# A change to a kernel

A Trainium2 kernel in raw Bass. Each change is traced through the code before it is run; then its result is given, and at the end why.

## The inputs

From the reference program:

~~~python
D_MODEL = 1024
BATCH = 1
SEQ = 256
DEPTH = 2
N_A_LAYERS = DEPTH // 2
N_B_LAYERS = DEPTH - N_A_LAYERS
NSA_HEADS = 16
NSA_KV_HEADS = 4
NSA_GROUP = NSA_HEADS // NSA_KV_HEADS
HEAD_DIM = 64
CMP_BLOCK = 32
CMP_STRIDE = 16
SEL_BLOCK = 64
SEL_TOP_N = 16
WINDOW = 512
PHI_HIDDEN = 256
NSA_Q_W = NSA_HEADS * HEAD_DIM
NSA_KV_W = NSA_KV_HEADS * HEAD_DIM
NSA_IN_W = NSA_Q_W + 6 * NSA_KV_W + 3 * NSA_HEADS
DIFF_HEADS = 8
DIFF_QK_DIM = 64
DIFF_V_DIM = 128
DIFF_Q_W = DIFF_HEADS * 2 * DIFF_QK_DIM
DIFF_V_W = DIFF_HEADS * DIFF_V_DIM
ROT_DIM = HEAD_DIM // 4
ROPE_THETA = 500000.0
FFN_DIM = 2752
CONV_WIDTH = 3
Q_BLOCK = 128
EPS = 1e-6
NEG = -1e30
FORCE = 1e4
kernel_name = "yoco_nsa_diffattn_convglu_trunk"
_drawn_inputs = setup_inputs
def setup_inputs(seed: int = 0) -> dict:
    key = jax.random.key(seed)
    ks = jax.random.split(key, 24)
    f32 = jnp.float32
    def nrm(k, shape, fan):
        return jax.random.normal(k, shape, f32) * (fan ** -0.5)
    def gain(k, shape):
        return 1.0 + 0.02 * jax.random.normal(k, shape, f32)
    NA, NB = N_A_LAYERS, N_B_LAYERS
    return {
        "x": jax.random.normal(ks[0], (BATCH, SEQ, D_MODEL), f32),
        "attn_norm_g": gain(ks[1], (DEPTH, D_MODEL)),
        "ffn_norm_g": gain(ks[2], (DEPTH, D_MODEL)),
        "nsa_w_in": nrm(ks[3], (NA, D_MODEL, NSA_IN_W), D_MODEL),
        "nsa_w_out": nrm(ks[4], (NA, NSA_Q_W, D_MODEL), NSA_Q_W),
        "nsa_phi_pe": 0.1 * jax.random.normal(ks[5], (NA, 2, CMP_BLOCK, HEAD_DIM), f32),
        "nsa_phi_w1": nrm(ks[6], (NA, 2, CMP_BLOCK * HEAD_DIM, PHI_HIDDEN), CMP_BLOCK * HEAD_DIM),
        "nsa_phi_b1": 0.02 * jax.random.normal(ks[7], (NA, 2, PHI_HIDDEN), f32),
        "nsa_phi_w2": nrm(ks[8], (NA, 2, PHI_HIDDEN, HEAD_DIM), PHI_HIDDEN),
        "kv_norm_g": gain(ks[9], (D_MODEL,)),
        "kv_w": nrm(ks[10], (D_MODEL, DIFF_Q_W + DIFF_V_W), D_MODEL),
        "diff_w_q": nrm(ks[11], (NB, D_MODEL, DIFF_Q_W), D_MODEL),
        "diff_lambda": 0.1 * jax.random.normal(ks[12], (NB, 4, DIFF_QK_DIM), f32),
        "diff_subln_g": gain(ks[13], (NB, DIFF_V_DIM)),
        "diff_w_out": nrm(ks[14], (NB, DIFF_V_W, D_MODEL), DIFF_V_W),
        "ffn_w_in": nrm(ks[15], (DEPTH, D_MODEL, 2 * FFN_DIM), D_MODEL),
        "ffn_conv_w": nrm(ks[16], (DEPTH, CONV_WIDTH, 2 * FFN_DIM), CONV_WIDTH),
        "ffn_conv_b": 0.02 * jax.random.normal(ks[17], (DEPTH, 2 * FFN_DIM), f32),
        "ffn_w_out": nrm(ks[18], (DEPTH, FFN_DIM, D_MODEL), FFN_DIM),
        "final_norm_g": gain(ks[19], (D_MODEL,)),
    }
def setup_inputs(seed=0):
    import zlib
    import numpy as np
    out = dict(_drawn_inputs(seed))
    spreads = {}
    factors = {'attn_norm_g': 3.997,
     'nsa_phi_b1': 5.357,
     'kv_norm_g': 4.29,
     'diff_subln_g': 22.225,
     'final_norm_g': 8.031,
     'ffn_norm_g': 2.855,
     'ffn_conv_b': 3.061}
    for name, (base, spread) in spreads.items():
        noise = np.random.default_rng([zlib.crc32(name.encode()), seed]).standard_normal(out[name].shape)
        drawn = base * np.exp(spread * noise) if base else spread * noise
        out[name] = jnp.asarray(drawn.astype(out[name].dtype))
    for name, factor in factors.items():
        out[name] = (out[name] * factor).astype(out[name].dtype)
    return out
~~~

## The kernel

This version passes the check below. Parts that the changes do not touch are left out, as marked.

~~~python
import math
from contextlib import ExitStack
import numpy as np
import concourse.bass as bass
from concourse import mybir
F32 = mybir.dt.float32
F32R = mybir.dt.float32r
BF16 = mybir.dt.bfloat16
I32 = mybir.dt.int32
ALU = mybir.AluOpType
ACT = mybir.ActivationFunctionType
AX = mybir.AxisListType
P = 128
D, S = 1024, 256
TT = S // P
KT = D // P
HEADS, KVH, GROUP, HD = 16, 4, 4, 64
CMP_BLOCK, CMP_STRIDE = 32, 16
NCMP = S // CMP_STRIDE - 1
CP = NCMP + 1
PHI = 256
DH, DV = 8, 128
# ... lines 23 to 30 left out
KV_W = KVH * HD
# ... lines 32 to 35 left out
W = 2048
NPRM = 8
OW = D + NPRM
C_A, N_A = 0, 2 * NG
C_WO, N_WO = C_A + N_A, 4
C_F0 = C_WO + N_WO
C_KV, N_KV = C_F0 + NJ, 8
C_DQ, N_DQ = C_KV + N_KV, 4
# ... lines 44 to 50 stand in the diff
O_W2 = O_PE + 2 * CP
O_RM = O_W2 + 2 * 2 * P
O_LAM = O_RM + 8
O_COS = O_LAM + 4 * HD
O_SIN = O_COS + TT * ROT
# ... lines 56 to 59 left out
def width_of(s):
    return 4 * GROUPS[s // 2][1] if s < N_A else W
def stage_of(s):
    return s if s < C_WO else s + N_PHI
# ... lines 64 to 68 left out
in_hi in_lo in_used out_hi out_lo out_used conv_params
# ... lines 70 to 82 left out
def build(nc, a_x, a_cols, a_ident, a_identb, a_mask, a_groups, a_phi, a_wo, a_ffn_in, a_ffn_out, a_kv, a_dq, a_do, a_final, a_out):
    with ExitStack() as ctx:
        def sb(name, shape, dt=F32):
            return ctx.enter_context(nc.sbuf_tensor(name, shape, dt))
        sem = {n: ctx.enter_context(nc.semaphore(n)) for n in SEMS}
        stage_full = [sem["stage0_full"], sem["stage1_full"]]
# ... lines 89 to 94 left out
        stage = sb("stage", [P, 2, W])
        stage_out = sb("stage_out", [P, 2, OW])
        win_hi = sb("win_hi", [P, 2, W], F32R)
        win_lo = sb("win_lo", [P, 2, W], F32R)
# ... lines 99 to 110 left out
        tokA = sb("tokA", [P, TT, 16, HD])
        tokB = sb("tokB", [P, TT, 16, HD])
        vals = sb("vals", [P, TT, 1024])
        arena = sb("arena", [P, 6144])
# ... lines 115 to 119 left out
        psO = ctx.enter_context(nc.psum_tensor("psO", [P, 2, 512], F32))
        free_banks = [psT[:, 0], psT[:, 1], psO[:, 0], psO[:, 1]]
        kvc = arena[:, 0:1024].rearrange("p (t c) -> p t c", t=TT)
        k_tok = arena[:, 1024:2048].rearrange("p (t h d) -> p t h d", t=TT, d=HD)
        pairs = arena[:, 2048:3072].rearrange("p (v h u) -> p v h u", v=2, h=KVH)
        blocks = arena[:, 3072:5120].rearrange("p (v m h i) -> p v m h i", v=2, m=CP, h=KVH)
        kcT = arena[:, 5120:5120 + 2 * KVH * CP].rearrange("p (e g c) -> p e g c", e=2, g=KVH)
        probs = arena[:, 0:2048].rearrange("p (s h t k) -> p s h t k", s=2, h=2, t=2)
        pT = arena[:, 2048:6144].rearrange("p (s t h q) -> p s t h q", s=2, t=4, h=4)
        aT = arena[:, 2048:3072].rearrange("p (s h b q) -> p s h b q", s=2, h=2, b=2)
        conv = arena[:, 0:1024].rearrange("p (s g q) -> p s g q", s=2, g=2)
        silu = arena[:, 1024:1536].rearrange("p (s q) -> p s q", s=2)
        prod = arena[:, 1536:2048].rearrange("p (s q) -> p s q", s=2)
        squares = arena[:, 2048:4096].rearrange("p (t c) -> p t c", t=TT)
        tokA_flat = tokA[:, :, :, :].rearrange("p t h d -> p (t h d)")
        tokB_flat = tokB[:, :, :, :].rearrange("p t h d -> p (t h d)")
        cmp_s = tokA_flat[:, 0:512].rearrange("p (t h c) -> p t h c", t=TT, h=HEADS)
        cmp_p = tokA_flat[:, 512:1024].rearrange("p (t h c) -> p t h c", t=TT, h=HEADS)
        cmp_pT = tokA_flat[:, 1024:1536].rearrange("p (t b q) -> p t b q", t=TT, b=2)
        hid = tokA_flat[:, 0:512].rearrange("p (v f) -> p v f", v=2)[0:64]
        hid_a = tokA_flat[:, 512:1024].rearrange("p (v f) -> p v f", v=2)[0:64]
        hid_b = tokA_flat[:, 1024:1536].rearrange("p (v f) -> p v f", v=2)[0:64]
        hidT = tokA_flat[:, 1536:1664].rearrange("p (t c) -> p t c", t=2)
        hidTv = tokA_flat[:, 512:1536].rearrange("p (t g r c) -> p t g r c", t=2, g=KVH, r=8)
        vcmp = tokB_flat.rearrange("p (h d) -> p h d", h=HEADS)
        xs = tokB_flat.rearrange("p (t c) -> p t c", t=TT)
        o_tok = tokB_flat.rearrange("p (t h d) -> p t h d", t=TT, h=DH)
        final_g = tokA_flat[:, 0:D]
        vals_nsa = vals[:, :, :].rearrange("p t (y g u d) -> p t y g u d", y=2, g=KVH, u=2)
        ssq = stat[:, 0:TT]
        ms = stat[:, 2:2 + TT]
        rstd = stat[:, 4:4 + TT]
# ... lines 152 to 154 left out
        den = stat[:, 136:200].rearrange("p (u c) -> p u c", c=4)
        rec = stat[:, 200:264].rearrange("p (u c) -> p u c", c=4)
        fac = stat[:, 264:328].rearrange("p (u c) -> p u c", c=4)
# ... lines 158 to 164 left out
        neg_lam = stat[:, 556:557]
# ... lines 166 to 173 left out
        rowmask = cols[:, O_RM:O_LAM]
# ... lines 175 to 177 left out
        block = ctx.enter_context(nc.Block())
        @block.sync
        def _(sp):
# ... lines 181 to 184 left out
            def load(n, dst, src, prev_s, prev_phi):
                if prev_s is not None:
                    sp.wait_ge(sem["in_lo"], prev_s + 1)
                if prev_phi is not None:
                    sp.wait_ge(sem["phi_used"], prev_phi + 1)
                sp.dma_start(dst, src).then_inc(stage_full[n % 2], 16)
# ... lines 191 to 207 left out
            def load_ffn(layer, first):
# ... lines 209 to 214 left out
                with sp.Fori(f0, f0 + NJ - 3, 2) as n:
                    for b in range(2):
                        sp.wait_ge(sem["in_lo"], n + (first - f0 + b + 1))
                        sp.dma_start(stage[:, b, :], ffn_in[2 + b:][n]).then_inc(stage_full[b], 16)
# ... lines 219 to 235 left out
        def _(pe_):
# ... lines 237 to 241 left out
            def wait_chunk(s):
                pe_.wait_ge(sem["in_hi"], 2 * (s + 1))
                pe_.wait_ge(sem["in_lo"], s + 1)
# ... lines 245 to 253 left out
            def project(s0, h_hi, h_lo, out, width, k_tiles, h_waits=None, between=None):
                for half in range(2):
# ... lines 256 to 267 left out
                    last.then_inc(sem["in_used"], 1)
                    if half == 0 and between is not None:
                        between()
            def out_project(s0, h_hi, h_lo, h_waits, per_chunk, between=None):
                for c in range(4):
# ... lines 273 to 276 left out
                    for t in range(TT):
                        for k in range(2):
                            kk = 2 * c + k
                            for n in range(2):
                                cs = slice(k * D + n * 512, k * D + n * 512 + 512)
# ... lines 282 to 285 left out
                    last.then_inc(sem["in_used"], 1)
                    if between is not None:
                        between(c)
            def ffn(layer, first):
                f0 = layer * NJ
                def up(j, b, h_waits=None):
                    slot = (first + b) % 2
                    pe_.wait_ge(sem["in_hi"], 2 * j + 2 * (first + 1))
                    pe_.wait_ge(sem["in_lo"], j + (first + 1))
                    for g in range(2):
                        for k in range(KT):
# ... lines 297 to 299 left out
                            cs = slice(k * 2 * P + g * P, k * 2 * P + g * P + P)
# ... lines 301 to 306 left out
                    last.then_inc(sem["in_used"], 1)
# ... lines 308 to 380 left out
            def nsa_scores(u):
                g, t, m2 = UNITS[u]
                m, nk = 2 * g + m2, (t + 1) * P
# ... lines 384 to 386 left out
                else:
                    pe_.wait_ge(sem["smax"], u - 1)
                    pe_.wait_ge(sem["probs"], 4 * (u - 1))
# ... lines 390 to 425 left out
            def cmp_scores(t):
                for m in range(KT):
                    last = mm(psO[:, m // 4, (m % 4) * P:(m % 4 + 1) * P], qT[:, m, t * P:(t + 1) * P],
                              kcT.rearrange("p e g c -> p (e g c)"), start=True, stop=True)
                last.then_inc(sem["cmp_scores"], 1)
# ... lines 431 to 433 left out
            for v in range(2):
                for half in range(2):
                    i = 2 * v + half
                    pe_.wait_ge(stage_full[i % 2], 16 * ((N_A + i) // 2 + 1))
                    for m in range(8):
                        mg = 8 * half + m
                        last = mm(psO[0:64, 0, v * PHI:(v + 1) * PHI], blocks[:, v, mg, :, :].rearrange("p h i -> p (h i)"),
                                  stage[:, i % 2, m * PHI:(m + 1) * PHI], start=mg == 0, stop=mg == CP - 1)
# ... lines 442 to 447 left out
            for v in range(2):
                for c in range(2):
                    last = pe_.transpose(psO[:, 1, (2 * v + c) * 64:(2 * v + c + 1) * 64], hid[:, v, c * P:(c + 1) * P], ident[0:64, 0:64])
            last.then_inc(sem["hidT_bank"], 1)
            pe_.wait_ge(sem["hidT_ready"], 1)
# ... lines 453 to 458 stand in the diff
                    last = mm(psO[:, 1, g * P:(g + 1) * P],
# ... lines 460 to 474 stand in the diff
                                                 cmp_p[:, t, 8 * b:8 * b + 8, :].rearrange("p h c -> p (h c)"), ident[:, :])
# ... lines 476 to 483 stand in the diff
            for y in range(2):
                nsa_pv(len(UNITS) // 2 - 1, y)
            out_project(C_WO, hB_hi, hB_lo, 0, 2 * TT)
            def wait_scaled(n):
                def f(b):
# ... lines 489 to 525 left out
            def diff_scores(u):
                hp, t = u // TT, u % TT
                nk = (t + 1) * P
# ... lines 529 to 531 left out
                for e in range(2):
                    h = 2 * hp + e
                    bank = psA[:, 2 * (u % 2) + e, :].rearrange("p (c k) -> p c k", c=2)
                    for c in range(2):
                        mm(bank[:, c, 0:nk], qrT[:, h, t * P:(t + 1) * P], keysT[:, c, h * S:h * S + nk], start=True, stop=False)
                        last = mm(bank[:, c, t * P:nk], identb[:, :], cmask[:, :], start=False, stop=True)
                last.then_inc(sem["dscores"], 1)
            def diff_transpose(u):
                hp, t = u // TT, u % TT
                pe_.wait_ge(sem["dmixed"], 2 * (u + 1))
                if u >= 2:
                    pe_.wait_ge(sem["dT_ready"], u - 1)
                for e in range(2):
                    for b in range(t + 1):
                        last = pe_.transpose(psT[:, u % 2, (e * 2 + b) * P:(e * 2 + b + 1) * P], probs[:, u % 2, e, 0, b * P:(b + 1) * P], ident[:, :])
                last.then_inc(sem["dT_bank"], 1)
            def diff_pv(u):
# ... lines 549 to 555 stand in the diff
                        last = mm(psO[:, u % 2, e * DV:(e + 1) * DV], aT[:, u % 2, e, b, :], vals[:, b, h * DV:(h + 1) * DV],
                                  start=b == 0, stop=b == t)
                last.then_inc(sem["do_bank"], 1)
            ND = DH // 2 * TT
            diff_scores(0)
            diff_scores(1)
            for u in range(ND):
                diff_transpose(u)
                if u + 2 < ND:
# ... lines 565 to 567 left out
            diff_pv(ND - 1)
            def heads_T(b):
                pe_.wait_ge(sem["sub_scaled"], b + 1)
                for kk in range(2):
                    for t in range(TT):
                        last = pe_.transpose(free_banks[b][:, (kk * TT + t) * P:(kk * TT + t + 1) * P], o_tok[:, t, 2 * b + kk, :], ident[:, :])
                last.then_inc(sem["oT2_bank"], 1)
            def next_heads(c):
                if c < 2:
                    heads_T(c + 2)
            heads_T(0)
            heads_T(1)
# ... lines 580 to 585 stand in the diff
                n, w = stage_of(s), width_of(s)
                act.wait_ge(stage_full[n % 2], 16 * (n // 2 + 1))
                if s >= 2:
                    act.wait_ge(sem["in_used"], s - 1)
                for h in halves:
                    cs = slice(h * w // 2, (h + 1) * w // 2)
                    act.activation(win_hi[:, s % 2, cs], stage[:, n % 2, cs], ACT.Copy).then_inc(sem["in_hi"], 1)
            def h_hi(dst, off, inst, lo_done=0):
                for k in range(KT):
# ... lines 595 to 598 left out
                    act.activation(dst[:, k, :], free_banks[k // 2][:, (k % 2) * S:(k % 2 + 1) * S], ACT.Copy,
                                   scale=gain(off, k)).then_inc(sem["xT_hi"], 1)
# ... lines 601 to 604 left out
            def normalise(n, wait_x):
                norm(n, wait_x)
                act.wait_ge(sem["rstd"], n + 1)
                for t in range(TT):
                    act.activation(xs[:, t, D // 2:D], x[:, t, D // 2:D], ACT.Copy, scale=rstd[:, t:t + 1]).then_inc(sem["scaled_act"], 1)
# ... lines 610 to 615 left out
            def ffn(layer, first, normalise):
                f0 = layer * NJ
                def split_in(j, b, h):
                    slot = (first + b) % 2
                    if h == 0:
                        act.wait_ge(stage_full[slot], 8 * j + (16 * (stage_of(first + b) // 2 + 1) - 8 * b))
                        act.wait_ge(sem["in_used"], j + (first - 1))
                    act.activation(win_hi[:, slot, h * W // 2:(h + 1) * W // 2], stage[:, slot, h * W // 2:(h + 1) * W // 2],
                                   ACT.Copy).then_inc(sem["in_hi"], 1)
                def split_out(j, b, wait=True):
# ... lines 626 to 628 left out
                    act.activation(wout_hi[:, b, :], stage_out[:, b, 0:D], ACT.Copy).then_inc(sem["out_hi"], 1)
                def step(j, b, split_next=True, split_wout=True, late=False):
# ... lines 631 to 633 left out
                    for g in range(2):
                        if g == 1:
                            act.wait_ge(sem["in_used"], j + (first + 1))
                        act.activation(conv[:, b, g, :], (psT, psO)[g][:, b, 0:S], ACT.Identity,
                                       bias=prm[:, b, 4 * g + 3:4 * g + 4], scale=prm[:, b, 4 * g + 2:4 * g + 3]).then_inc(sem["conv0"], 1)
# ... lines 639 to 647 left out
                    act.activation(act_hi[:, b, :], prod[:, b, :], ACT.Copy).then_inc(sem["a_hi"], 1)
# ... lines 649 to 672 left out
            for c in range(N_A):
                if c % 2 and c < N_A - 1:
# ... lines 675 to 678 left out
                    act.wait_ge(sem["in_used"], c + 1)
                    for t in range(TT):
# ... lines 681 to 684 left out
                        if kind == "q":
                            nh, h0 = Q_HEADS[g], Q_HEAD0[g]
                            if g == 3:
                                act.activation(gz[:, t, :], bank[:, nh * HD:width], ACT.Copy, scale=r).then_inc(sem["gate_z"], 1)
# ... lines 689 to 693 left out
                    if g == 3:
                        act.wait_ge(sem["gate_z"], 2)
                        act.activation(gz, gz, ACT.Exp, scale=-1.0).then_inc(sem["gate_e"], 1)
                if c + 2 < N_A:
                    split(c + 2)
                if c == 3:
                    for v in range(2):
                        act.wait_ge(sem["pair_T"], v + 1)
                        for r in range(2):
                            act.activation(pairs[r * 64:r * 64 + 64, v, 0:KVH:2, :].rearrange("p h (t u) -> p h t u", t=TT),
                                           psT[0:64, v, :].rearrange("p (h t r u) -> p r h t u", h=2, t=TT, r=2)[:, r],
                                           ACT.Copy).then_inc(sem["pair_act"], 1)
                if c in (9, 10):
                    for i in range(4 * (c - 9), 4 * (c - 9) + 4, 2):
                        act.wait_ge(sem["qT_bank"], i + 1)
                        act.activation(qT[:, i:i + 2, :].rearrange("p m q -> p (m q)"), free_banks[i % 4], ACT.Copy).then_inc(sem["qT_act"], 1)
            act.wait_ge(sem["zero"], 3)
            for pr in range(2):
                act.wait_ge(sem["kT_bank"], pr + 1)
                for e in range(2):
                    act.activation(keysT[e * 64:e * 64 + 64, e, 2 * pr * 512:(2 * pr + 1) * 512], psT[0:64, pr, :],
                                   ACT.Copy).then_inc(sem["kT_act"], 1)
            act.wait_ge(sem["in_used"], N_A)
            act.activation(vals_nsa[:, 1, :, :, :, :].rearrange("p y g u d -> p (y g) u d"),
                           psA[:, 3, :].rearrange("p (h d) -> p h d", d=HD).unsqueeze(2).to_broadcast([P, 8, 2, HD]),
                           ACT.Copy, scale=rstd[:, 1:2]).then_inc(sem["proj_act"], 1)
            def exps(u, t, pre, waits_free):
                nk = (t + 1) * P
                act.wait_ge(sem[pre + "negmax"], u + 1)
                waits_free(u)
                for e in range(2):
                    for y in range(2):
                        act.activation(probs[:, u % 2, e, y, 0:nk], psA[:, 2 * (u % 2) + e, y * S:y * S + nk], ACT.Exp,
                                       bias=nmx[:, u, 2 * e + y:2 * e + y + 1], scale=SCALE,
                                       accum_out=den[:, u, 2 * e + y:2 * e + y + 1]).then_inc(sem[pre + "probs"], 1)
            def free_nsa(u):
                if u >= 2:
                    act.wait_ge(sem["pT_bank"], u - 1)
            NU = KVH * TT * 2
            def nsa_rest(u):
                g, t, m2 = u // 4, (u // 2) % 2, u % 2
                nb = t + 1
                act.wait_ge(sem["pT_bank"], u + 1)
                if u >= 4 and m2 == 0:
                    act.wait_ge(sem["oT_bank"], u // 2 - 1)
                act.activation(pT[:, (u // 2) % 2, 0:2 * nb, 2 * m2, :], psT[:, 0, 0:2 * nb * P].rearrange("p (i q) -> p i q", q=P),
                               ACT.Copy).then_inc(sem["pT_act"], 1)
            def oT_hi(w):
                g, t = w // TT, w % TT
                act.wait_ge(sem["oT_bank"], w + 1)
                for e in range(2):
                    act.activation(hB_hi[e * 64:e * 64 + 64, 2 * g:2 * g + 2, t * P:(t + 1) * P],
                                   psO[e * 64:e * 64 + 64, w % 2, :].rearrange("p (m e q) -> p e m q", m=2, e=2)[:, e],
# ... lines 747 to 756 stand in the diff
                           psO[:, 1, 128:256].rearrange("p (x c) -> p x c", c=CP).unsqueeze(2).to_broadcast([P, 2 * KVH, 8, CP]),
                           ACT.Copy, scale=0.5).then_inc(sem["hidT_ready"], 1)
            act.wait_ge(sem["kcmp_bank"], 1)
# ... lines 760 to 766 stand in the diff
            for u in range(2, NU):
                nsa_rest(u)
                if u == 3:
                    act.wait_ge(sem["cmpT_bank"], 1)
# ... lines 771 to 778 stand in the diff
            split(C_WO + 2)
            split(C_WO + 3)
            ffn(0, C_F0, lambda: normalise(1, x_new(0)))
            h_hi(hA_hi, O_KG, 2)
            norm(2, x_new(1))
            h_hi(hB_hi, O_AG + KT, 2, 2 * KT)
            act.wait_ge(sem["rstd"], 3)
            for c in range(12):
                g = c // 2
                if c % 2:
                    act.wait_ge(sem["in_used"], C_KV + c + 1)
                    for t in range(TT):
                        bank = psA[:, 2 * (g % 2) + t, :]
                        r = rstd[:, t:t + 1]
                        if g in (0, 1, 4, 5):
                            dst = tokA if g < 2 else tokB
                            last = act.activation(dst[:, t, 8 * (g % 2):8 * (g % 2) + 8, :], bank.rearrange("p (h d) -> p h d", d=HD),
                                                  ACT.Copy, scale=r)
                        elif t == 1:
                            last = act.activation(vals[:, t, (g - 2) * 512:(g - 1) * 512], bank, ACT.Copy, scale=r)
                    last.then_inc(sem["proj_act"], 1)
                if c == 7:
                    for i in range(4):
                        act.wait_ge(sem["dk_bank"], i + 1)
                        act.activation(keysT[0:64, 0, i * 512:(i + 1) * 512], free_banks[i][0:64, :], ACT.Copy).then_inc(sem["dk_act"], 1)
                split(C_KV + c + 2)
            for i in range(0, 4):
                act.wait_ge(sem["dq_bank"], i + 1)
                act.activation(qrT[:, 2 * i:2 * i + 2, :].rearrange("p m q -> p (m q)"), free_banks[i], ACT.Copy).then_inc(sem["dq_done"], 1)
            act.wait_ge(sem["lam_sum"], 2)
            act.activation(lame, lam2, ACT.Exp).then_inc(sem["lam_exp"], 1)
            def free_diff(u):
                if u >= 2:
                    act.wait_ge(sem["dT_bank"], u - 1)
# ... lines 813 to 821 stand in the diff
            exps(1, 1, "d", free_diff)
            for u in range(ND):
                if u + 2 < ND:
                    exps(u + 2, u % TT, "d", free_diff)
                if u >= 2:
                    head_squares(u - 2)
            head_squares(ND - 2)
            head_squares(ND - 1)
            for b in range(4):
                if b == 3:
                    split(C_DO + 2)
                act.wait_ge(sem["oT2_bank"], b + 1)
                act.activation(hB_hi[:, 2 * b:2 * b + 2, :].rearrange("p m q -> p (m q)"), free_banks[b], ACT.Copy,
                               scale=gain(O_SG, 0)).then_inc(sem["oT_hi"], 1)
            split(C_DO + 3)
            ffn(1, C_F1, lambda: normalise(3, x_new(2)))
            norm(4, x_new(3))
        @block.vector
        def _(dve):
            sub = ALU.subtract
            def split(s, halves=(0, 1)):
                n, w = stage_of(s), width_of(s)
                for h in halves:
                    cs = slice(h * w // 2, (h + 1) * w // 2)
                    dve.wait_ge(sem["in_hi"], 2 * s + h + 1)
                    last = dve.tensor_tensor(win_lo[:, s % 2, cs], stage[:, n % 2, cs], win_hi[:, s % 2, cs].bitcast(F32), sub)
                if 1 in halves:
                    last.then_inc(sem["in_lo"], 1)
# ... lines 850 to 852 left out
            def h_lo(dst, src_hi, off, inst):
                for k in range(KT):
                    n_hi[0] += 1
                    dve.wait_ge(sem["xT_hi"], n_hi[0] + n_hi[0] % 2)
                    dve.scalar_tensor_tensor(dst[:, k, :], free_banks[k // 2][:, (k % 2) * S:(k % 2 + 1) * S], gain(off, k),
                                             src_hi[:, k, :].bitcast(F32), ALU.mult, sub).then_inc(sem["xT_lo"], 1)
            def rsqrt(m, t, out, out_sem):
# ... lines 860 to 862 left out
                dve.tensor_scalar(out.bitcast(I32), m.bitcast(I32), -0.5, float(0x5F3759DF), ALU.mult, ALU.add).then_inc(sem["newton"], 1)
                for it in range(3):
                    newton_done()
                    dve.scalar_tensor_tensor(t, out, -0.5, out, ALU.mult, ALU.mult).then_inc(sem["newton"], 1)
                    newton_done()
                    dve.tensor_tensor(t, t, m, ALU.mult).then_inc(sem["newton"], 1)
                    newton_done()
                    dve.scalar_tensor_tensor(out, t, 1.5, out, ALU.add, ALU.mult).then_inc(sem["newton" if it < 2 else out_sem], 1)
            def norm(n):
                dve.wait_ge(sem["square"], TT * (n + 1))
                dve.tensor_scalar(ms, ssq, 1.0 / D, EPS, ALU.mult, ALU.add).then_inc(sem["mean_sq"], 1)
# ... lines 874 to 877 left out
            def rope(src, dst, nh):
# ... lines 879 to 882 left out
                dve.tensor_tensor(t1, src[:, :, :, 0:ROT], c, ALU.mult).then_inc(sem["rope_t1"], 1)
                for a in range(2):
                    sn = sinv[:, :, a * half:(a + 1) * half].unsqueeze(2).to_broadcast([P, TT, nh, half])
                    dve.tensor_tensor(t2[:, :, :, a * half:(a + 1) * half], src[:, :, :, (1 - a) * half:(2 - a) * half], sn,
                                      ALU.mult).then_inc(sem["rope_t2"], 1)
                dve.wait_ge(sem["rope_t1"], n_rope[0])
                dve.wait_ge(sem["rope_t2"], 2 * n_rope[0])
                dve.tensor_tensor(dst[:, :, :, 0:ROT], t1, t2, ALU.add).then_inc(sem["rope_done"], 1)
                dve.wait_ge(sem["rope_done"], n_rope[0])
            def add_y(done, count):
                n_y[0] += 1
                for t in range(TT):
# ... lines 895 to 898 left out
                    dve.tensor_tensor(x[:, t, :], psA[:, 2 * t:2 * t + 2, :].rearrange("p n c -> p (n c)"), x[:, t, :], ALU.add).then_inc(sem["x_new"], 1)
            def normalise(n, chunks):
                add_y("in_used", chunks)
                norm(n)
                for t in range(TT):
                    dve.tensor_scalar(xs[:, t, 0:D // 2], x[:, t, 0:D // 2], rstd[:, t:t + 1], None, ALU.mult).then_inc(sem["scaled_dve"], 1)
            def ffn(layer, first, normalise):
                f0 = layer * NJ
                def split_in(j, b, h):
                    slot = (first + b) % 2
                    dve.wait_ge(sem["in_hi"], 2 * j + (2 * first + h + 1))
                    cs = slice(h * W // 2, (h + 1) * W // 2)
                    last = dve.tensor_tensor(win_lo[:, slot, cs], stage[:, slot, cs], win_hi[:, slot, cs].bitcast(F32), sub)
                    if h == 1:
                        last.then_inc(sem["in_lo"], 1)
# ... lines 914 to 917 left out
                def tap(j, b, g, k, wait, done):
                    wait()
                    dve.scalar_tensor_tensor(conv[:, b, g, k:S], (psT, psO)[g][:, b, 0:S - k], prm[:, b, 4 * g + 2 - k:4 * g + 3 - k],
                                             conv[:, b, g, k:S], ALU.mult, ALU.add).then_inc(sem[done], 1)
                def step(j, b, split_next=True, split_wout=True):
# ... lines 923 to 930 left out
                    dve.tensor_tensor(prod[:, b, :], silu[:, b, :], conv[:, b, 1, :], ALU.mult).then_inc(sem["prod"], 1)
# ... lines 932 to 958 left out
            for c in range(N_A):
                g = c // 2
                kind, width = GROUPS[g]
                if c % 2 and kind != "v":
                    dve.wait_ge(sem["in_used"], c + 1)
# ... lines 964 to 993 left out
                if c == 7:
                    dve.wait_ge(sem["gate_e"], 1)
                    dve.tensor_scalar(gz, gz, 1.0, None, ALU.add).then_inc(sem["gate_e1"], 1)
# ... lines 997 to 1007 left out
            dve.wait_ge(sem["in_used"], N_A)
            dve.tensor_scalar(vals_nsa[:, 0, :, :, :, :].rearrange("p y g u d -> p (y g) u d"),
                              psA[:, 2, :].rearrange("p (h d) -> p h d", d=HD).unsqueeze(2).to_broadcast([P, 8, 2, HD]),
                              rstd[:, 0:1], None, ALU.mult).then_inc(sem["proj_dve"], 1)
            lam_in = cols[:, O_LAM:O_COS].rearrange("p (a b d) -> p a b d", a=2, b=2)
            dve.tensor_tensor(rope_t[:, 0, :, 0:4, :].rearrange("p a h r -> p a (h r)"), lam_in[:, :, 0, :], lam_in[:, :, 1, :], ALU.mult).then_inc(sem["lam_prod"], 1)
            dve.wait_ge(sem["lam_prod"], 1)
            dve.tensor_reduce(lam2, rope_t[:, 0, :, 0:4, :].rearrange("p a h r -> p a (h r)"), AX.X, ALU.add).then_inc(sem["lam_sum"], 2)
            def maxima(u, t, pre):
                nk = (t + 1) * P
                dve.wait_ge(sem[pre + "scores"], u + 1)
                dve.tensor_reduce(mx[:, u, :], psA[:, 2 * (u % 2):2 * (u % 2) + 2, :].rearrange("p e (y k) -> p (e y) k", y=2)[:, :, 0:nk],
                                  AX.X, ALU.max).then_inc(sem[pre + "smax"], 1)
                dve.wait_ge(sem[pre + "smax"], u + 1)
                dve.tensor_scalar(nmx[:, u, :], mx[:, u, :], -SCALE, None, ALU.mult).then_inc(sem[pre + "negmax"], 1)
            def reciprocals(u, pre):
                dve.wait_ge(sem[pre + "probs"], 4 * (u + 1))
                dve.reciprocal(rec[:, u, :], den[:, u, :]).then_inc(sem[pre + "recip"], 1)
# ... lines 1026 to 1036 left out
            def scale_probs(u):
                g, t, m2 = u // 4, (u // 2) % 2, u % 2
                reciprocals(u, "")
                h0 = 2 * (2 * g + m2)
                dve.tensor_tensor(fac[:, u, :].rearrange("p (e y) -> p e y", e=2), rec[:, u, :].rearrange("p (e y) -> p e y", e=2),
                                  gates[:, t, h0:h0 + 2, 1:3], ALU.mult).then_inc(sem["factor"], 1)
                dve.wait_ge(sem["factor"], u + 1)
                for e in range(2):
                    for y in range(2):
                        pr_ = probs[:, u % 2, e, y, 0:(t + 1) * P]
                        dve.tensor_scalar(pr_, pr_, fac[:, u, 2 * e + y:2 * e + y + 1], None, ALU.mult).then_inc(sem["scaled_p"], 1)
            def copy_pT(u):
                m2, nb = u % 2, (u // 2) % 2 + 1
                dve.wait_ge(sem["pT_bank"], u + 1)
                if u >= 4 and m2 == 0:
                    dve.wait_ge(sem["oT_bank"], u // 2 - 1)
                dve.tensor_copy(pT[:, (u // 2) % 2, 0:2 * nb, 2 * m2 + 1, :], psT[:, 1, 0:2 * nb * P].rearrange("p (i q) -> p i q", q=P)).then_inc(sem["pT_dve"], 1)
# ... lines 1054 to 1080 stand in the diff
                for mq in range(2):
                    for a in range(2):
                        g = 2 * mq + a
                        src = psO[:, mq, a * 256:(a + 1) * 256].rearrange("p (m e g c) -> p g m e c", m=2, e=2, g=KVH)[:, g]
                        dst = cmp_s[:, t, 4 * g:4 * g + 4, :].rearrange("p (m e) c -> p m e c", e=2)
                        dve.tensor_tensor(dst, src, mk, ALU.add).then_inc(sem["cmp_masked"], 1)
            dve.wait_ge(sem["cmp_masked"], 8)
            dve.tensor_reduce(cmx, cmp_s, AX.X, ALU.max).then_inc(sem["cmp_max"], 1)
# ... lines 1089 to 1094 stand in the diff
                dve.tensor_reduce(csum, cmp_p, AX.X, ALU.add).then_inc(sem["cmp_sum"], 1)
                dve.wait_ge(sem["cmp_sum"], 1)
                dve.reciprocal(crec, csum).then_inc(sem["cmp_recip"], 1)
                dve.wait_ge(sem["cmp_recip"], 1)
                dve.tensor_tensor(cfac, crec, gates[:, :, :, 0], ALU.mult).then_inc(sem["cmp_gate"], 1)
                dve.wait_ge(sem["cmp_gate"], 1)
                dve.tensor_tensor(cfac, cfac, cols[:, O_CV:O_CV + TT].unsqueeze(2).to_broadcast([P, TT, HEADS]), ALU.mult).then_inc(sem["cmp_valid"], 1)
                dve.wait_ge(sem["cmp_valid"], 1)
                dve.tensor_tensor(cmp_p, cmp_p, cfac.unsqueeze(3).to_broadcast(bc), ALU.mult).then_inc(sem["cmp_p"], 1)
            for u in range(2, NU):
                copy_pT(u)
                if u >= 4 and u % 2 == 0:
                    oT_lo(u // 2 - 2)
                if u + 1 < NU:
                    scale_probs(u + 1)
                if u == 2:
# ... lines 1111 to 1118 stand in the diff
            split(C_WO + 3)
            ffn(0, C_F0, lambda: normalise(1, C_WO + N_WO))
            add_y("out_used", NJ)
            h_lo(hA_lo, hA_hi, O_KG, 2)
            split(C_KV + 1)
            norm(2)
            h_lo(hB_lo, hB_hi, O_AG + KT, 2)
            for c in range(12):
                g = c // 2
                if c % 2:
                    dve.wait_ge(sem["in_used"], C_KV + c + 1)
# ... lines 1130 to 1135 left out
                    else:
                        dve.tensor_scalar(vals[:, 0, (g - 2) * 512:(g - 1) * 512], psA[:, 2 * (g % 2), :], rstd[:, 0:1], None, ALU.mult).then_inc(sem["proj_dve"], 1)
# ... lines 1138 to 1140 left out
                        dve.tensor_copy(keysT[64:128, 1, i * 512:(i + 1) * 512], free_banks[i][64:128, :]).then_inc(sem["dk_dve"], 1)
                split(C_KV + c + 2)
            dve.wait_ge(sem["lam_exp"], 1)
            dve.tensor_tensor(neg_lam, lame[:, 1:2], lame[:, 0:1], sub).then_inc(sem["lam_diff"], 1)
            dve.wait_ge(sem["lam_diff"], 1)
# ... lines 1146 to 1168 stand in the diff
            for u in range(ND):
                nb = u % TT + 1
                dve.wait_ge(sem["dT_bank"], u + 1)
# ... lines 1172 to 1191 stand in the diff
                dve.tensor_tensor(o_tok[:, :, hs, :], o_tok[:, :, hs, :], r_sub[:, :, hs].unsqueeze(3).to_broadcast([P, TT, 2, DV]),
                                  ALU.mult).then_inc(sem["sub_scaled"], 1)
            def heads_lo(b):
                dve.wait_ge(sem["oT_hi"], 2 * KVH * TT + b + 1)
                dve.scalar_tensor_tensor(hB_lo[:, 2 * b:2 * b + 2, :].rearrange("p m q -> p (m q)"), free_banks[b], gain(O_SG, 0),
                                         hB_hi[:, 2 * b:2 * b + 2, :].rearrange("p m q -> p (m q)").bitcast(F32), ALU.mult, sub).then_inc(sem["oT_lo"], 1)
# ... lines 1198 to 1204 left out
            split(C_DO + 2)
            heads_lo(3)
            split(C_DO + 3)
# ... lines 1208 to 1211 left out
            for t in range(TT):
                dve.scalar_tensor_tensor(x[:, t, :], x[:, t, :], rstd[:, t:t + 1], final_g, ALU.mult, ALU.mult).then_inc(sem["out_ready"], 1)
def _layout(i):
# ... lines 1215 to 1246 left out
    rowmask = ((rows[:, None] // CP == np.arange(8)[None, :]) & (rows[:, None] % CP < NCMP)).astype(f)
# ... lines 1248 to 1281 left out
~~~

## The check

Each version is built for the chip and then run in the instruction-level simulator with its race detector on. The run must end, and the outputs must be finite and agree with the reference within bounds. A version can fail by a data race, a semaphore race, a deadlock, NaN or inf, wrong values, a read of memory that it has not written, or a refusal by the build. The simulator fills memory that was never written with NaN and refuses most reads of bytes that still belong to an earlier tile.

## Change 1, to the kernel above

~~~diff
--- before.py
+++ after.py
@@ -44,7 +44,6 @@
 C_DO, N_DO = C_DQ + N_DQ, 4
 C_F1 = C_DO + N_DO
 C_END = C_F1 + NJ
-W_OUT_SPLITS = (4, 5, 8, 9)
 N_PHI = 4
 O_AG, O_FG, O_KG, O_SG = 0, 2 * KT, 4 * KT, 5 * KT
 O_PE = O_SG + 1
@@ -453,6 +452,11 @@
             for c in range(2):
                 last = mm(psO[:, 0, 0:64], w2[:, 0, c, :], hidT[:, c, :], start=c == 0, stop=c == 1)
             last.then_inc(sem["kcmp_bank"], 1)
+            pe_.wait_ge(sem["kcmp_ready"], 2)
+            cmp_scores(0)
+            pe_.wait_ge(sem["cmp_masked"], 4)
+            cmp_scores(1)
+            pe_.wait_ge(sem["cmp_masked"], 8)
             pe_.wait_ge(sem["hidT_ready"], 2)
             for g in range(KVH):
                 for c in range(2):
@@ -460,15 +464,11 @@
                               hidTv[:, c, g, :, :].rearrange("p r c -> p (r c)"),
                               w2[:, 1, c, :], start=c == 0, stop=c == 1)
             last.then_inc(sem["vcmp_bank"], 1)
-            pe_.wait_ge(sem["kcmp_ready"], 2)
-            pe_.wait_ge(sem["vcmp_ready"], 2)
-            cmp_scores(0)
-            pe_.wait_ge(sem["cmp_masked"], 4)
-            cmp_scores(1)
             for u in range(2, len(UNITS)):
                 nsa_transpose(u)
                 if u == 3:
                     pe_.wait_ge(sem["cmp_p"], 1)
+                    pe_.wait_ge(sem["vcmp_ready"], 2)
                     for t in range(TT):
                         for b in range(2):
                             last = pe_.transpose(psO[:, 1, (2 * t + b) * P:(2 * t + b + 1) * P],
@@ -476,8 +476,6 @@
                     last.then_inc(sem["cmpT_bank"], 1)
                 if u + 2 < len(UNITS):
                     nsa_scores(u + 2)
-                if u == 2:
-                    pe_.wait_ge(sem["cmp_masked"], 8)
                 if u == 3:
                     pe_.wait_ge(sem["cmpT_ready"], 1)
                 nsa_pv(u // 2 - 1, u % 2)
@@ -549,7 +547,7 @@
                 hp, t = u // TT, u % TT
                 pe_.wait_ge(sem["dT_ready"], u + 1)
                 if u >= 2:
-                    pe_.wait_ge(sem["do_ready"], u - 1)
+                    pe_.wait_ge(sem["do_ready"], 2 * (u - 1))
                 for e in range(2):
                     h = 2 * hp + e
                     for b in range(t + 1):
@@ -580,6 +578,20 @@
             out_project(C_DO, hB_hi, hB_lo, 2 * KVH * TT, 1, next_heads)
             xT(3, xs, wait_scaled(2))
             ffn(1, C_F1)
+        @block.gpsimd
+        def _(pool):
+            for s in (C_WO, C_WO + 1):
+                n = stage_of(s)
+                pool.wait_ge(stage_full[n % 2], 16 * (n // 2 + 1))
+                pool.wait_ge(sem["in_used"], s - 1)
+                for h in range(2):
+                    cs = slice(h * W // 2, (h + 1) * W // 2)
+                    pool.tensor_copy(win_hi[:, s % 2, cs], stage[:, n % 2, cs]).then_inc(sem["in_hi"], 1)
+                for h in range(2):
+                    cs = slice(h * W // 2, (h + 1) * W // 2)
+                    pool.wait_ge(sem["in_hi"], 2 * s + h + 1)
+                    last = pool.tensor_tensor(win_lo[:, s % 2, cs], stage[:, n % 2, cs], win_hi[:, s % 2, cs].bitcast(F32), ALU.subtract)
+                last.then_inc(sem["in_lo"], 1)
         @block.scalar
         def _(act):
             def split(s, halves=(0, 1)):
@@ -747,10 +759,11 @@
                                    ACT.Copy).then_inc(sem["oT_hi"], 1)
             exps(0, 0, "", free_nsa)
             exps(1, 0, "", free_nsa)
+            nsa_rest(0)
             act.wait_ge(sem["hid_y"], 1)
             act.activation(hid_b, hid_a, ACT.Tanh, scale=math.sqrt(2 / math.pi)).then_inc(sem["hid_t"], 1)
-            nsa_rest(0)
             nsa_rest(1)
+            exps(2, 1, "", free_nsa)
             act.wait_ge(sem["hidT_bank"], 1)
             act.activation(hidT.rearrange("p t c -> p (t c)"), psO[:, 1, 0:128], ACT.Copy, scale=0.5).then_inc(sem["hidT_ready"], 1)
             act.activation(hidTv.rearrange("p t g r c -> p (t g) r c"),
@@ -760,7 +773,6 @@
             for e in range(2):
                 act.activation(kcT[e * 64:e * 64 + 64, e, :, :].rearrange("p g c -> p (g c)"), psO[e * 64:e * 64 + 64, 0, 0:64],
                                ACT.Copy).then_inc(sem["kcmp_ready"], 1)
-            exps(2, 1, "", free_nsa)
             exps(3, 1, "", free_nsa)
             act.wait_ge(sem["cmp_shift"], 1)
             act.activation(cmp_p, cmp_s, ACT.Exp, scale=SCALE).then_inc(sem["cmp_exp"], 1)
@@ -771,8 +783,6 @@
                     act.activation(cmp_pT.rearrange("p t b q -> p (t b q)"), psO[:, 1, :], ACT.Copy).then_inc(sem["cmpT_ready"], 1)
                 if u + 2 < NU:
                     exps(u + 2, ((u + 2) // 2) % 2, "", free_nsa)
-                if u in W_OUT_SPLITS:
-                    split(C_WO + W_OUT_SPLITS.index(u) // 2, (W_OUT_SPLITS.index(u) % 2,))
                 if u >= 3 and u % 2 == 1:
                     oT_hi(u // 2 - 1)
             oT_hi(NU // 2 - 1)
@@ -813,9 +823,13 @@
             ND = DH // 2 * TT
             def head_squares(u):
                 hp, t = u // TT, u % TT
-                act.wait_ge(sem["do_ready"], u + 1)
+                act.wait_ge(sem["do_bank"], u + 1)
+                for e in range(2):
+                    act.activation(o_tok[:, t, 2 * hp + e, :], psO[:, u % 2, e * DV:(e + 1) * DV], ACT.Copy,
+                                   scale=rec[:, u, 2 * e:2 * e + 1]).then_inc(sem["do_ready"], 1)
                 for e in range(2):
                     h = 2 * hp + e
+                    act.wait_ge(sem["do_ready"], 2 * u + e + 1)
                     act.activation(arena[:, 3072 + (2 * u + e) * P:3072 + (2 * u + e + 1) * P], o_tok[:, t, h, :], ACT.Square,
                                    accum_out=sq_sub[:, t * DH + h:t * DH + h + 1]).then_inc(sem["do_sq"], 1)
             exps(0, 0, "d", free_diff)
@@ -1054,27 +1068,21 @@
             maxima(0, 0, "")
             maxima(1, 0, "")
             scale_probs(0)
+            scale_probs(1)
             dve.wait_ge(sem["phi_used"], N_PHI)
             dve.tensor_tensor(hid, psO[0:64, 0, :].rearrange("p (v f) -> p v f", v=2), b1, ALU.add).then_inc(sem["hid_z"], 1)
+            copy_pT(0)
             dve.wait_ge(sem["hid_z"], 1)
             dve.tensor_tensor(hid_a, hid, hid, ALU.mult).then_inc(sem["hid_z2"], 1)
             dve.wait_ge(sem["hid_z2"], 1)
             dve.tensor_scalar(hid_b, hid_a, 0.044715, 1.0, ALU.mult, ALU.add).then_inc(sem["hid_w"], 1)
             dve.wait_ge(sem["hid_w"], 1)
             dve.tensor_tensor(hid_a, hid_b, hid, ALU.mult).then_inc(sem["hid_y"], 1)
-            copy_pT(0)
-            scale_probs(1)
+            maxima(2, 1, "")
             dve.wait_ge(sem["hid_t"], 1)
             dve.scalar_tensor_tensor(hid, hid_b, 1.0, hid, ALU.add, ALU.mult).then_inc(sem["hid_ready"], 1)
-            maxima(2, 1, "")
             copy_pT(1)
             maxima(3, 1, "")
-            dve.wait_ge(sem["vcmp_bank"], 1)
-            for b in range(2):
-                dve.tensor_tensor(vcmp[:, 8 * b:8 * b + 8, :].rearrange("p (g j) d -> p g j d", g=2),
-                                  psO[:, 1, 2 * b * P:(2 * b + 2) * P].rearrange("p (g d) -> p g d", g=2).unsqueeze(2).to_broadcast([P, 2, 4, P]),
-                                  rowmask.rearrange("p (g j) -> p g j", g=2).unsqueeze(3).to_broadcast([P, 2, 4, P]),
-                                  ALU.mult).then_inc(sem["vcmp_ready"], 1)
             for t in range(TT):
                 dve.wait_ge(sem["cmp_scores"], t + 1)
                 mk = cols[:, O_CM + t * CP:O_CM + (t + 1) * CP].unsqueeze(1).unsqueeze(1).to_broadcast([P, 2, 2, CP])
@@ -1089,6 +1097,12 @@
             dve.wait_ge(sem["cmp_max"], 1)
             bc = [P, TT, HEADS, CP]
             dve.tensor_tensor(cmp_s, cmp_s, cmx.unsqueeze(3).to_broadcast(bc), sub).then_inc(sem["cmp_shift"], 1)
+            dve.wait_ge(sem["vcmp_bank"], 1)
+            for b in range(2):
+                dve.tensor_tensor(vcmp[:, 8 * b:8 * b + 8, :].rearrange("p (g j) d -> p g j d", g=2),
+                                  psO[:, 1, 2 * b * P:(2 * b + 2) * P].rearrange("p (g d) -> p g d", g=2).unsqueeze(2).to_broadcast([P, 2, 4, P]),
+                                  rowmask.rearrange("p (g j) -> p g j", g=2).unsqueeze(3).to_broadcast([P, 2, 4, P]),
+                                  ALU.mult).then_inc(sem["vcmp_ready"], 1)
             scale_probs(2)
             def compressed_probs():
                 dve.wait_ge(sem["cmp_exp"], 1)
@@ -1111,8 +1125,6 @@
                     compressed_probs()
                 if u + 2 < NU:
                     maxima(u + 2, ((u + 2) // 2) % 2, "")
-                if u in W_OUT_SPLITS:
-                    split(C_WO + W_OUT_SPLITS.index(u) // 2, (W_OUT_SPLITS.index(u) % 2,))
             oT_lo(NU // 2 - 2)
             oT_lo(NU // 2 - 1)
             split(C_WO + 2)
@@ -1146,23 +1158,16 @@
             dve.tensor_scalar(neg_lam, neg_lam, -LAM_INIT, None, ALU.add).then_inc(sem["lam_ready"], 1)
             dve.wait_ge(sem["lam_ready"], 1)
             ND = DH // 2 * TT
-            def out_heads(u):
-                hp, t = u // TT, u % TT
-                dve.wait_ge(sem["do_bank"], u + 1)
-                dve.tensor_copy(o_tok[:, t, 2 * hp:2 * hp + 2, :], psO[:, u % 2, 0:2 * DV].rearrange("p (h d) -> p h d", h=2)).then_inc(sem["do_ready"], 1)
             def mix_probs(u):
                 nk = (u % TT + 1) * P
                 reciprocals(u, "d")
                 r2 = rec[:, u, :].rearrange("p (e c) -> p e c", e=2)
-                dve.tensor_scalar(fac[:, u, 0:2], r2[:, :, 1], neg_lam, None, ALU.mult).then_inc(sem["dfactor"], 1)
+                d2 = den[:, u, :].rearrange("p (e c) -> p e c", e=2)
+                dve.scalar_tensor_tensor(fac[:, u, 0:2], d2[:, :, 0], neg_lam, r2[:, :, 1], ALU.mult, ALU.mult).then_inc(sem["dfactor"], 1)
                 dve.wait_ge(sem["dfactor"], u + 1)
                 for e in range(2):
-                    p1 = probs[:, u % 2, e, 1, 0:nk]
-                    dve.tensor_scalar(p1, p1, fac[:, u, e:e + 1], None, ALU.mult).then_inc(sem["dscaled"], 1)
-                for e in range(2):
                     p0 = probs[:, u % 2, e, 0, 0:nk]
-                    dve.wait_ge(sem["dscaled"], 2 * u + e + 1)
-                    dve.scalar_tensor_tensor(p0, p0, rec[:, u, 2 * e:2 * e + 1], probs[:, u % 2, e, 1, 0:nk], ALU.mult, ALU.add).then_inc(sem["dmixed"], 1)
+                    dve.scalar_tensor_tensor(p0, probs[:, u % 2, e, 1, 0:nk], fac[:, u, e:e + 1], p0, ALU.mult, ALU.add).then_inc(sem["dmixed"], 1)
             maxima(0, 0, "d")
             maxima(1, 1, "d")
             mix_probs(0)
@@ -1172,20 +1177,16 @@
                 if u >= 2:
                     dve.wait_ge(sem["do_bank"], u - 1)
                 dve.tensor_copy(aT[:, u % 2, :, 0:nb, :], psT[:, u % 2, :].rearrange("p (e b q) -> p e b q", e=2, b=2)[:, :, 0:nb, :]).then_inc(sem["dT_ready"], 1)
-                if u >= 2:
-                    out_heads(u - 2)
                 if u + 1 < ND:
                     mix_probs(u + 1)
                 if u + 2 < ND:
                     maxima(u + 2, u % TT, "d")
-            out_heads(ND - 2)
-            out_heads(ND - 1)
             dve.wait_ge(sem["do_sq"], 2 * ND)
             dve.tensor_scalar(ms_sub, sq_sub, 1.0 / (DV * LAM_OUT ** 2), EPS / LAM_OUT ** 2, ALU.mult, ALU.add).then_inc(sem["sub_ms"], 1)
             dve.wait_ge(sem["sub_ms"], 1)
             rsqrt(ms_sub, newton_sub, rstd_sub, "sub_rstd")
             dve.wait_ge(sem["sub_rstd"], 1)
-            dve.wait_ge(sem["do_ready"], ND)
+            dve.wait_ge(sem["do_ready"], 2 * ND)
             r_sub = rstd_sub.rearrange("p (t h) -> p t h", t=TT)
             def scale_heads(b):
                 hs = slice(2 * b, 2 * b + 2)
~~~

### Trace

1. Hunks in diff order.
- Constants: `W_OUT_SPLITS` is removed.
- PE: both `cmp_scores` calls move ahead of the value matmuls that read `hidTv`. They are fenced by `kcmp_ready` 2, `cmp_masked` 4 and `cmp_masked` 8. The `vcmp_ready` wait moves to u == 3.
- PE `diff_pv`: `do_ready` is now awaited at `2 * (u - 1)`.
- GpSimd: a new block splits chunks C_WO and C_WO+1, incrementing `in_hi` and `in_lo`.
- ACT: `nsa_rest(0)` goes before the tanh, `exps(2)` goes before the `hidT_bank` wait, and the weight splits are dropped.
- ACT `head_squares`: it now evacuates psO into `o_tok`, scaled by `rec`.
- DVE: `scale_probs(1)`, `copy_pT(0)` and `maxima(2)` move earlier. The `vcmp` products move after `cmp_shift`.
- DVE: `out_heads` goes, and `mix_probs` uses the factor neg_lam·den0/den1.

2. Can the earlier DVE work deadlock the NSA start?
- `scale_probs(1)` needs `probs` 8. ACT gives that from `exps(0)` and `exps(1)`, before anything that changed.
- `copy_pT(0)` needs `pT_bank` 1. The old DVE also passed it before `hid_ready`, so PE issues that transpose without needing `hid_ready`.
- `maxima(2)` now stands before `hid_ready` and needs `scores` 3. The place of `nsa_scores(2)` relative to PE's `hid_ready` wait lies in the left-out lines 442 to 447. It is not guessed at.
- ACT `exps(2)` needs `negmax` 3 and `pT_bank` 1, and neither depends on `hidT_bank`.

3. Does `cmp_scores(0)` overwrite a live psO bank?
- It writes `psO[:, m // 4, ...]`, which is banks 0 and 1.
- Bank 1 columns 0:256 hold the hidden transposes. ACT reads 0:128 into `hidT` and 128:256 into `hidTv`.
- Only then does ACT wait for `kcmp_bank` and read bank 0 for the two `kcmp_ready` increments. ScalarE is a strict FIFO by the Trainium skill's PSUM page, so `kcmp_ready` 2 follows both bank 1 reads.
- `cmp_scores(1)` waits `cmp_masked` 4, when all four additions of t=0 have read the banks.
- The value matmuls then write bank 1 after `cmp_masked` 8, so no score is lost there.

4. Does `kcT` survive? It lies at arena 5120:5248. `pT` slot 1 is 4096:6144 and is first written for u=2 after `pT_bank` 3. PE still issues both `cmp_scores` before `nsa_transpose(2)`, which keeps that pair ordered.

5. The moved matmuls read `hidTv`. Does it still hold its values that late? Among the views of `tokA_flat` are:
- `cmp_s` and `hid`: 0:512.
- `cmp_p` and `hid_a`: 512:1024.
- `cmp_pT` and `hid_b`: 1024:1536.
- `hidTv`: 512:1536, shape t=2, g=4, r=8, c=16, so index c=0 of the matmul loop covers 512:1024.

`cmp_p` and the first half of `hidTv` are therefore the same bytes.

6. Order of the `cmp_p` write against the `hidTv` reads.
- PE: `pe_.wait_ge(sem["cmp_masked"], 8)`, `pe_.wait_ge(sem["hidT_ready"], 2)`, then eight matmuls over `hidTv[:, c, g, :, :]`, then `vcmp_bank`.
- DVE: waits `cmp_masked` 8, reduces to `cmx`, waits `cmp_max` 1, and subtracts into `cmp_s` with `cmp_shift`. Only after that does it execute `dve.wait_ge(sem["vcmp_bank"], 1)`.
- ACT: `exps(3, ...)`, `act.wait_ge(sem["cmp_shift"], 1)`, then `act.activation(cmp_p, cmp_s, ACT.Exp, ...)`, writing 512:1024.
- From `cmp_masked` 8 there are two independent branches. One is PE's reads of 512:1536; the other is DVE reduce, DVE subtract and ACT's write of 512:1024.

7. Is there any other wait in ACT that covers the reads?
- `exps(3)` waits `negmax` 4 and `pT_bank` 2. Both can be reached without the value matmuls, since the u=0 and u=1 transposes and the scores of u=0 to u=3 precede them on PE.
- ACT's kcT writes wait `kcmp_bank`, which is also before them.
- ACT's later `nsa_rest(2)` waits `pT_bank` 3, but it stands after the exponential.
- Before the change, PE issued the value matmuls before `cmp_scores`, so `cmp_scores`, `cmp_masked` and `cmp_shift` carried the order. The move removed that path, and nothing replaces it. This is an unordered SBUF read and write.

8. The matmuls will usually start first, since the other branch has two vector passes. That is timing only. No semaphore holds ACT back, so a race detector has an unordered pair.

9. Later consumer of `vcmp`: PE waits `vcmp_ready` 2 before writing the probability transposes into bank 1 at u == 3. DVE's `vcmp` reads of bank 1 are finished by then, and this pair is ordered.

10. GpSimd split of C_WO: are its `in_hi` increments mixed with ACT's?
- The wait `in_used` ≥ N_A-1 alone leaves chunk N_A-1 open.
- Stage slot N_A+4 is refilled only after `phi_used`. PE reaches the phi matmuls after all projections, so all 2·N_A `in_hi` increments are in, provided the left-out load calls pass `prev_phi`.
- Operands are SBUF only, which GpSimd may access.

11. Chunk C_WO+1 against ACT's `split(C_WO + 2)`.
- ACT waits `in_used` ≥ C_WO+1 and its stage slot. Both follow chunk C_WO only.
- GpSimd's two `in_hi` increments for C_WO+1 are not ordered before ACT's two for C_WO+2.
- PE's `in_hi` ≥ 2(C_WO+2) for chunk C_WO+1 can be met by either pair. By the printed waits this is a semaphore race too, but much later in the run.

12. Differential part.
- P0 + neg_lam·(den0/den1)·P1, scaled afterwards by rec0, equals P0/den0 + neg_lam·P1/den1, so the values agree.
- ACT increments `do_ready` twice per unit. At u=2, `diff_pv` waits for 2; at u=7 it waits for 12; DVE at the end waits for 16, which matches ND=8.
- The `rec` that ACT reads was written by DVE before `dmixed`, hence before `do_bank`. The squares wait 2u+e+1, which covers the same-engine read of `o_tok`.

13. Weighing. The `hidTv`/`cmp_p` overlap is unordered on every schedule and comes first, in the compressed-attention phase. The `in_hi` mix on chunk C_WO+1 comes later, at the output projection. A deadlock through `nsa_scores(2)` rests on unseen lines and carries little weight. The forecast is a reported data race between PE's value matmuls reading `hidTv` and ScalarE's exponential writing `cmp_p`.

Verdict before the run: it fails with a data race (chance of passing: 4 in 100).

### Result

The version failed with a data race.

~~~text
RaceCondition: Single-core race (core 0)
WRITE(tokA) without proper synchronization with prior op READ(tokA) which is PE instruction #439, but this WRITE is only synchronized with PE instructions through #438.
Prior Instruction I-772 :  PE Matmult wait:S[hidT_ready]>=2 out=[dt.float32@psO_set+512:[[1024, 128], [1, 128]]] in=[dt.float32@cols_set+329:[[1459, 128], [1, 128]], dt.float32@tokA_set+512:[[2048, 128], [1, 128]]] start_tensor_calc=True stop_tensor_calc=False tile_size=(128, 128) tile_position=(0, 0) 
Current Instruction I-2714 : ACT Activation wait:S[cmp_shift]>=1 out=[dt.float32@tokA_set+512:[[2048, 128], [1, 512]]] in=[dt.float32@tokA_set:[[2048, 128], [1, 512]], 0, 0.125, 0] func=ActivationFunctionType.Exp  update:S[cmp_exp]++1
~~~

## Why change 1 failed

Another version passed the same check. Against the failing version:

~~~diff
--- before.py
+++ after.py
@@ -139,7 +139,7 @@
         hid_a = tokA_flat[:, 512:1024].rearrange("p (v f) -> p v f", v=2)[0:64]
         hid_b = tokA_flat[:, 1024:1536].rearrange("p (v f) -> p v f", v=2)[0:64]
         hidT = tokA_flat[:, 1536:1664].rearrange("p (t c) -> p t c", t=2)
-        hidTv = tokA_flat[:, 512:1536].rearrange("p (t g r c) -> p t g r c", t=2, g=KVH, r=8)
+        hidTv = arena[:, 3072:4096].rearrange("p (t g r c) -> p t g r c", t=2, g=KVH, r=8)
         vcmp = tokB_flat.rearrange("p (h d) -> p h d", h=HEADS)
         xs = tokB_flat.rearrange("p (t c) -> p t c", t=TT)
         o_tok = tokB_flat.rearrange("p (t h d) -> p t h d", t=TT, h=DH)
@@ -786,6 +786,7 @@
                 if u >= 3 and u % 2 == 1:
                     oT_hi(u // 2 - 1)
             oT_hi(NU // 2 - 1)
+            act.wait_ge(sem["in_lo"], C_WO + 2)
             split(C_WO + 2)
             split(C_WO + 3)
             ffn(0, C_F0, lambda: normalise(1, x_new(0)))
~~~

PE now runs `cmp_scores(1)`, waits for `cmp_masked` 8, and only then issues the matmuls that read `hidTv`. That view was `tokA_flat[:, 512:1536]`, and its c=0 half, 4·8·16 = 512 elements, is exactly `cmp_p`, 512:1024.

After `cmp_masked` 8, DVE reduces and subtracts, and raises `cmp_shift`. ACT waits for that and writes `cmp_p` with `Exp`. DVE waits for `vcmp_bank` only after `cmp_shift`, so nothing carries the matmul reads to ACT. The message agrees: I-2714 writes `tokA_set+512`, I-772 reads it as PE #439, and ACT is ordered only through #438, likely the last score matmul. In the code before the change, the value matmuls preceded `cmp_scores`, and DVE took `vcmp_bank` before masking.

The repair places `hidTv` in `arena[:, 3072:4096]`, which cures this overlap. `blocks` there has been consumed by then, and `pT` slot 0 serves t=0, whose two blocks fill only 2048:3072.

The rule comes from the message and from the Trainium skill's big-picture page: engines synchronise only through semaphores, and unsynchronised access to one memory is a real hazard. A chip could be harmed if the exponential overtook a read; it was not run.

The trace in hindsight. The forecast was right. Steps 5 to 7 decided it: the shared bytes 512:1024, then the missing path from PE's reads to ACT's write; the message names that same pair. The deadlock doubt in step 2 rested on left-out lines; the run reached ACT's exponential, which follows `maxima(2)`, so it is settled there. Step 10 rests on left-out load calls. The second fault of step 11, two unordered pairs of `in_hi` increments, was not reached in this run. The passing version does not have it: `act.wait_ge(sem["in_lo"], C_WO + 2)` holds ACT until GpSimd has finished chunk C_WO+1.

To carry over. When a read of a buffer with overlapping views is moved later on one engine, list every later write to the same bytes and find a semaphore path from the moved read to each. A wait that formerly came after the read may now come before it.
